# A change to a kernel

A Trainium2 kernel in raw Bass for eight cores. Each change is traced through the code before it is run; then its result is given, and at the end why.

## The inputs

From the reference program:

~~~python
D_MODEL = 1024
BATCH = 8
SEQ = 4096
DEPTH = 4
N_META = 16
N_A_LAYERS = DEPTH // 2
N_B_LAYERS = DEPTH - N_A_LAYERS
RET_HEADS = 4
RET_QK_DIM = D_MODEL // RET_HEADS
RET_V_DIM = 2 * D_MODEL // RET_HEADS
RET_CHUNK = 128
RET_PROJ = 2 * RET_HEADS * RET_QK_DIM + 2 * RET_HEADS * RET_V_DIM
SWA_HEADS = 16
SWA_KV_HEADS = 4
SWA_GROUP = SWA_HEADS // SWA_KV_HEADS
SWA_HEAD_DIM = 64
SWA_WINDOW = 128
FFN_HIDDEN = -(-8 * D_MODEL // (3 * 256)) * 256
RMS_EPS = 1e-6
GN_EPS = 1e-6
kernel_name = "retnet_yoco_swa_sink_alibi_meta_trunk"
def setup_inputs(seed: int = 0) -> dict:
    key = jax.random.key(seed)
    ks = jax.random.split(key, 14)
    resid_scale = (2.0 * DEPTH) ** -0.5
    def nrm(k, shape, fan_in, scale=1.0):
        return jax.random.normal(k, shape, jnp.float32) * (scale * fan_in ** -0.5)
    def gain(k, shape):
        return 1.0 + 0.02 * jax.random.normal(k, shape, jnp.float32)
    return {
        "x": jax.random.normal(ks[0], (BATCH, SEQ, D_MODEL), jnp.float32),
        "meta_tokens": jax.random.normal(ks[1], (N_META, D_MODEL), jnp.float32),
        "mix_norm": gain(ks[2], (DEPTH, D_MODEL)),
        "ffn_norm": gain(ks[3], (DEPTH, D_MODEL)),
        "ret_w_in": nrm(ks[4], (N_A_LAYERS, D_MODEL, RET_PROJ), D_MODEL),
        "ret_w_out": nrm(ks[5], (N_A_LAYERS, RET_HEADS * RET_V_DIM, D_MODEL), RET_HEADS * RET_V_DIM, resid_scale),
        "kv_norm": gain(ks[6], (D_MODEL,)),
        "kv_w": nrm(ks[7], (D_MODEL, 2 * SWA_KV_HEADS * SWA_HEAD_DIM), D_MODEL),
        "swa_w_q": nrm(ks[8], (N_B_LAYERS, D_MODEL, SWA_HEADS * SWA_HEAD_DIM), D_MODEL),
        "swa_w_o": nrm(ks[9], (N_B_LAYERS, SWA_HEADS * SWA_HEAD_DIM, D_MODEL), SWA_HEADS * SWA_HEAD_DIM, resid_scale),
        "swa_sinks": 0.5 * jax.random.normal(ks[10], (N_B_LAYERS, SWA_HEADS), jnp.float32),
        "ffn_w_in": nrm(ks[11], (DEPTH, D_MODEL, 2 * FFN_HIDDEN), D_MODEL),
        "ffn_w_out": nrm(ks[12], (DEPTH, FFN_HIDDEN, D_MODEL), FFN_HIDDEN, resid_scale),
        "final_norm": gain(ks[13], (D_MODEL,)),
    }
~~~

## The kernel

This version passes the check below. Parts that the changes do not touch are left out, as marked.

~~~python
import contextlib
import numpy as np
import concourse.bass as bass
import concourse.mybir as mybir
from concourse.bass_utils import run_bass_kernel_spmd
F32 = mybir.dt.float32
BF16 = mybir.dt.bfloat16
AF = mybir.ActivationFunctionType
ALU = mybir.AluOpType
AX = mybir.AxisListType
D = 1024
SEQ = 4096
NMETA = 16
RH, DK, DV = 4, 256, 512
FH = 2816
NFC = FH // 128
NGRP = 8
RMS_EPS = 1e-6
GN_EPS = 1e-6
BIG = 1.0e30
SLAB = 4096
def slab_plan():
    plan = []
    for l in range(2):
        for h in range(4):
            for w in ("qk", "v", "g"):
                plan.append((("ret", l, w, h), 4096))
        for s in range(4):
            plan.append((("ret", l, "o", s), 4096))
        for s in range(11):
            plan.append((("ffn", l, "in", s), 4096))
        for s in range(8):
            plan.append((("ffn", l, "out", s), NFC * 128))
    for s in range(2):
        plan.append((("kv", 0, "k", s), 2048))
    plan.append((("kv", 0, "v", 0), 2048))
    for l in range(2, 4):
        for s in range(4):
            plan.append((("swa", l, "q", s), 2048))
        for s in range(4):
            plan.append((("swa", l, "o", s), 2048))
        for s in range(11):
            plan.append((("ffn", l, "in", s), 4096))
        for s in range(8):
            plan.append((("ffn", l, "out", s), NFC * 128))
    return plan
PLAN = slab_plan()
SID = {k: i for i, (k, n) in enumerate(PLAN)}
SCOLS = [n for k, n in PLAN]
NSLAB = len(PLAN)
def _b_in(W, cols_list):
    K = W.shape[0] // 128
    out = np.zeros((128, SLAB), np.float32)
    o4 = out[:, : len(cols_list) * K * 128].reshape(128, len(cols_list), K, 128)
    Wr = W.reshape(K, 128, W.shape[1])
    for jj, cols in enumerate(cols_list):
        o4[:, jj] = Wr[:, :, cols].transpose(1, 0, 2)
    return out
def _a_in(W, col0, ncols):
    K = W.shape[0] // 128
    out = np.zeros((128, SLAB), np.float32)
    o3 = out[:, : K * ncols].reshape(128, K, ncols)
    o3[:] = W.reshape(K, 128, W.shape[1])[:, :, col0:col0 + ncols].transpose(1, 0, 2)
    return out
def _b_out(W, dchunks):
    NF = W.shape[0] // 128
    out = np.zeros((128, SLAB), np.float32)
    o4 = out[:, : len(dchunks) * NF * 128].reshape(128, len(dchunks), NF, 128)
    Wr = W.reshape(NF, 128, W.shape[1])
    for ii, dc in enumerate(dchunks):
        o4[:, ii] = Wr[:, :, dc * 128:(dc + 1) * 128].transpose(1, 0, 2)
    return out
def build_slabs(ret_w_in, ret_w_out, kv_w, swa_w_q, swa_w_o, ffn_w_in, ffn_w_out):
    wsl = np.zeros((NSLAB, 128, SLAB), np.float32)
    ar = np.arange(128)
    a64 = np.arange(64)
    for i, (key, n) in enumerate(PLAN):
        kind, l, what, s = key
        if kind == "ret":
            Wi = ret_w_in[l]
            if what == "qk":
# ... lines 82 to 87 left out
            else:
                wsl[i] = _b_out(ret_w_out[l], [2 * s, 2 * s + 1])
        elif kind == "ffn":
            if what == "in":
                cl = []
                for pp in range(2):
                    j = 2 * s + pp
                    cl.append(j * 128 + ar)
                    cl.append(FH + j * 128 + ar)
                wsl[i] = _b_in(ffn_w_in[l], cl)
            else:
# ... lines 99 to 111 left out
C_IDENT = 0
C_XS = 128
C_KS = C_XS + 512
C_MASK = C_KS + 512
C_NDM = C_MASK + 128
C_GCOL = C_NDM + 16
C_SINK = C_GCOL + 80
NCS = C_SINK + 32
C_NDW = NCS
NCW = C_NDW + 272
def ret_consts():
    hh = np.arange(RH, dtype=np.float32)
    lg = np.log1p(-np.exp2(-5.0 - hh)).astype(np.float32)
    return lg
# ... lines 126 to 152 left out
CELL = 64
class Space:
    def __init__(self, nbytes, cell=CELL):
        self.cell = cell
        n = (nbytes + cell - 1) // cell
        self.lw = [None] * n
        self.rd = [None] * n
def _dsz(dt):
    return 2 if dt == BF16 else 4
def cells_of(ap, CELL=CELL):
# ... lines 163 to 166 left out
    free = list(dims[1:])
    if not free:
        runs = [(off, 1)]
    else:
# ... lines 171 to 181 left out
        for st, ct in outer:
            if st == 0:
                continue
            starts = [s + k * st for s in starts for k in range(ct)]
            if len(starts) > 512:
                break
        if len(starts) > 512:
            lo = off
            hi = off + sum(st * (ct - 1) for st, ct in free) + 1
            runs = [(lo, hi - lo)]
        else:
            runs = [(s, blen) for s in starts]
    cells = set()
    for s, ln in runs:
        b0 = s * dsz
# ... lines 197 to 199 left out
def hpush(h, x):
    h.append(x)
    i = len(h) - 1
    while i:
        j = (i - 1) >> 1
        if h[j] <= x:
            break
        h[i] = h[j]
        i = j
    h[i] = x
def hpop(h):
    top = h[0]
    x = h.pop()
    n = len(h)
    if n:
        i = 0
        while True:
            j = 2 * i + 1
            if j >= n:
                break
            if j + 1 < n and h[j + 1] < h[j]:
                j += 1
            if h[j] >= x:
# ... lines 223 to 227 left out
class Op:
    __slots__ = ("eng", "fn", "deps", "who", "inc", "embed", "dur", "prio", "lag", "waits", "end", "start")
class Prog:
    ENGS = ("PE", "ACT", "DVE", "POOL", "SP")
    LAT = {"PE": 0.23, "ACT": 0.12, "DVE": 0.12, "POOL": 0.14, "SP": 0.0}
    def __init__(self, nc, sb_bytes):
        self.nc = nc
        self.ops = []
        self.sp = {"SB": Space(sb_bytes), "PSUM": Space(16384, 2048)}
        self.dram = {}
        self.streams = {k: [] for k in self.ENGS}
        self.cnt = {}
        self.bonus = 0
        self.ninstr = 0
    def _space(self, ap):
        s = str(ap.space)
        return self.sp["PSUM" if "PSUM" in s else "SB"]
    def emit(self, eng, fn, reads=(), writes=(), dr=(), dw=(), chan=None, embed=False, dur=0.1, lag=None):
        n = len(self.ops)
        deps = set()
        racc = []
        wacc = []
        for ap in reads:
            sp = self._space(ap)
            cs = cells_of(ap, sp.cell)
            racc.append((sp, cs))
            lwl = sp.lw
            for c in cs:
                if lwl[c] is not None:
                    deps.add(lwl[c])
        for ap in writes:
            sp = self._space(ap)
            cs = cells_of(ap, sp.cell)
            wacc.append((sp, cs))
            lwl = sp.lw
            rdl = sp.rd
            for c in cs:
                if lwl[c] is not None:
                    deps.add(lwl[c])
                if rdl[c]:
                    deps.update(rdl[c])
        for k in dr:
            st = self.dram.get(k)
            if st and st["lw"] is not None:
                deps.add(st["lw"])
        for k in dw:
            st = self.dram.get(k)
            if st:
                if st["lw"] is not None:
                    deps.add(st["lw"])
                deps.update(st["rd"])
        for sp, cs in racc:
            rdl = sp.rd
            for c in cs:
# ... lines 282 to 284 left out
                else:
                    rd.add(n)
        for sp, cs in wacc:
            lwl = sp.lw
            rdl = sp.rd
            for c in cs:
                lwl[c] = n
                rdl[c] = None
        for k in dr:
            self.dram.setdefault(k, {"lw": None, "rd": set()})["rd"].add(n)
        for k in dw:
            self.dram[k] = {"lw": n, "rd": set()}
        deps.discard(n)
        op = Op()
        op.eng = eng
        op.fn = fn
        op.deps = deps
        op.who = chan if chan is not None else eng
        op.inc = 16 if chan is not None else 1
        op.embed = embed
        op.dur = dur
        op.lag = self.LAT[eng] if lag is None else lag
        op.prio = n - self.bonus
        self.ops.append(op)
        return n
    def schedule(self):
        ops = self.ops
        N = len(ops)
        succ = [[] for _ in range(N)]
        left = [0] * N
        for i, op in enumerate(ops):
            left[i] = len(op.deps)
            for d in op.deps:
                succ[d].append(i)
        ready = [0.0] * N
        pend = {e: [] for e in self.ENGS}
# ... lines 321 to 327 left out
        for _ in range(N):
            best = None
            for e in self.ENGS:
                if avail[e]:
                    t = free[e]
                elif pend[e]:
                    t = max(free[e], pend[e][0][0])
                else:
                    continue
# ... lines 337 to 340 left out
            av = avail[e]
            while pe and pe[0][0] <= t:
                r, p, i = hpop(pe)
                hpush(av, (p, i))
# ... lines 345 to 347 left out
            if op.inc == 16:
                free[e] = t + 0.06
                s = max(t, dma_free)
                dma_free = s + op.dur
                end = dma_free + 2.0 + op.lag
# ... lines 353 to 355 left out
            op.end = end
            order.append(i)
            for j in succ[i]:
                o2 = ops[j]
# ... lines 360 to 365 left out
        self.order = order
        self.makespan = max(o.end for o in ops)
        pos = [None] * N
        cnt = self.cnt
        waited = {k: {} for k in self.ENGS}
        know = {}
        for i in order:
            op = ops[i]
            eng = op.eng
            need = {}
            for d in op.deps:
                p, v = pos[d]
                if p == eng and eng == "PE":
                    continue
                if need.get(p, 0) < v:
# ... lines 381 to 383 left out
            for p, v in sorted(need.items(), key=lambda kv: -know_size(know, kv)):
                if wd.get(p, 0) >= v:
                    continue
                wd[p] = v
                waits.append((p, v))
                kn = know.get((p, v))
                if kn:
# ... lines 391 to 396 left out
            know[(op.who, val)] = dict(wd)
            self.streams[eng].append((op.fn, waits, op.who, op.inc, op.embed))
            self.ninstr += 1 + len(waits)
    def replay(self, eng, e, sems):
        for fn, waits, who, inc, embed in self.streams[eng]:
            ws = list(waits)
            first = ws.pop() if (embed and ws) else None
            for p, v in ws:
                e.wait_ge(sems[p], v)
            ins = fn(e)
            if first is not None:
                ins._wait_ge(sems[first[0]], first[1])
            ins.then_inc(sems[who], inc)
def know_size(know, kv):
    return sum(know.get(kv, {}).values())
class Ring:
    def __init__(self, name, off, size, nchan):
        self.name, self.off, self.size, self.nchan = name, off, size, nchan
        self.pos = 0
        self.k = 0
    def take(self, n):
        if self.pos + n > self.size:
            self.pos = 0
        o = self.off + self.pos
        self.pos += n
        c = self.k % self.nchan
        self.k += 1
        return o, c
def build_program():
    nc = bass.Bass("TRN2", target_bir_lowering=False)
    x_d = nc.dram_tensor("x", [SEQ, D], F32, kind="ExternalInput").ap()
    meta_d = nc.dram_tensor("meta", [NMETA, D], F32, kind="ExternalInput").ap()
    wsl_d = nc.dram_tensor("wsl", [NSLAB, 128, SLAB], F32, kind="ExternalInput").ap()
    cst_d = nc.dram_tensor("cst", [128, NCW], F32, kind="ExternalInput").ap()
    out_d = nc.dram_tensor("out", [SEQ, D], F32, kind="ExternalOutput").ap()
    wsc_d = nc.dram_tensor("wsc", [NSLAB, 128, SLAB], BF16, kind="Internal").ap()
    std_d = nc.dram_tensor("std", [8, 128, 1024], F32, kind="Internal").ap()
    hsp_d = nc.dram_tensor("hsp", [2, 128, 4608], F32, kind="Internal").ap()
    class _A:
        off = 0
    def alloc(nbytes):
        o = (_A.off + 63) // 64 * 64
        _A.off = o + nbytes
        return o
# ... lines 441 to 467 left out
    SB_BYTES = _A.off
    assert SB_BYTES <= 212800, SB_BYTES
    es = contextlib.ExitStack()
    with es:
        ar_t = es.enter_context(nc.sbuf_tensor("arena", [128, SB_BYTES // 4], F32))
        ps_t = es.enter_context(nc.psum_tensor("psarena", [128, 8, 512], F32))
        AR = ar_t[:, :]
        ARB = AR.bitcast(BF16)
        PSF = ps_t[:, :, :].rearrange("p a b -> p (a b)")
        PSB = PSF.bitcast(BF16)
        def f32v(off, n):
            return AR[:, off // 4: off // 4 + n]
        def b16v(off, n):
            return ARB[:, off // 2: off // 2 + n]
        def psf(bank, boff, n):
            s = bank * 512 + boff // 4
            return PSF[:, s:s + n]
        def psb(bank, boff, n):
            s = bank * 1024 + boff // 2
            return PSB[:, s:s + n]
        P = Prog(nc, SB_BYTES + 64)
# ... lines 489 to 500 left out
        epsr = f32v(o_misc + 4, 1)
        xin = [f32v(o_gT + i * 4096, 1024) for i in range(2)]
        ost = [f32v(o_gT + 8192 + i * 4096, 1024) for i in range(2)]
        tt2 = [f32v(o_t + i * 2048, 512) for i in range(2)]
# ... lines 505 to 511 left out
        p_sb = [b16v(o_sm + 2304 + i * 576, 273) for i in range(3)]
        pT = [b16v(o_sm + 4032 + i * 768, 384) for i in range(3)]
        otok = b16v(o_sm + 6336, 1024)
        qT = [b16v(o_q + i * 1024, 512) for i in range(8)]
        class Part:
            pass
        def kvset(okb, ovt):
            s = Part()
            s.okb, s.ovt = okb, ovt
            s.KB = [b16v(okb + k * 1312, 656) for k in range(4)]
            s.Vt = [b16v(ovt + i * 512, 256) for i in range(6)]
            return s
        kv0 = kvset(o_KB, o_Vt)
        kv1 = kvset(o_Sf, o_Sf + 5248)
        Vbd = b16v(o_Vbd, 1024)
        pm4 = [b16v(o_pm4 + i * 128, 64) for i in range(2)]
        sm_i = [0]
        def small(n=1):
            i = sm_i[0]
            sm_i[0] = (i + 1) % 32
            return f32v(o_small + i * 64, n)
        rs16 = [f32v(o_small + (32 + i) * 64, 16) for i in range(2)]
        inv16 = [f32v(o_small + (34 + i) * 64, 16) for i in range(2)]
        h01 = [f32v(o_h01 + dc * W2 * 4, W2) for dc in range(8)]
        h01r = f32v(o_h01, 8 * W2).rearrange("p (d t) -> p d t", d=8)
        rstd01 = f32v(o_rstd, W2)
        xn01 = [b16v(o_xn + dc * W2 * 2, W2) for dc in range(8)]
        xnA = [x[:, 0:512] for x in xn01]
        xnB = [x[:, 512:1024] for x in xn01]
        sqA = [b16v(o_sqA + i * 1024, 512) for i in range(2)]
        sqB = [b16v(o_sqB + i * 1024, 512) for i in range(2)]
        hidA = [b16v(o_RF + i * 1024, 512) for i in range(22)]
        slots = []
        for s in range(3):
            p = Part()
            if s < 2:
                c0 = 16 + s * 512
                p.h = [x[:, c0:c0 + 512] for x in h01]
                p.hr = h01r[:, :, c0:c0 + 512]
                p.rstd = rstd01[:, c0:c0 + 512]
            else:
                p.h = [f32v(o_h2 + dc * 2048, 512) for dc in range(8)]
                p.hr = f32v(o_h2, 4096).rearrange("p (d t) -> p d t", d=8)
                p.rstd = f32v(o_rstd2, 512)
            p.pieces = [(0, 512)]
            slots.append(p)
        hd = Part()
        hd.h = h01
        hd.rstd = rstd01
        hd.pieces = [(0, 400), (400, 784), (784, 1040)]
        mt = Part()
        mt.h = [x[:, 0:16] for x in h01]
        mt.rstd = rstd01[:, 0:16]
        mt.pieces = [(0, 16)]
        xnp = [b16v(o_q + dc * 128, 64) for dc in range(8)]
        def nfree(ap):
            n = 1
            for st, ct in ap.ap[1:]:
                n *= ct
            return n
        def mm(out, lhsT, rhs, start, stop, skip=False):
            n = nfree(rhs)
            dur = max(n * 0.000417 + 0.003, 0.064)
            if skip:
                P.emit("PE", lambda e: e.matmul(out, lhsT=lhsT, rhs=rhs, start=start, stop=stop,
                                                skip_group_check=True), reads=[lhsT, rhs], writes=[out], dur=dur)
            else:
                P.emit("PE", lambda e: e.matmul(out, lhsT=lhsT, rhs=rhs, start=start, stop=stop),
                       reads=[lhsT, rhs], writes=[out], dur=dur)
        def tr(out, in_, ident):
            dur = 0.07 if in_.dtype == BF16 else 0.22
            P.emit("PE", lambda e: e.transpose(out, in_, ident), reads=[in_, ident], writes=[out], dur=dur)
        def act(out, in_, func, bias=None, scale=None, accum=None):
            rd = [in_]
            kw = {}
            dur = 0.17 + nfree(in_) * 0.00083
            if bias is not None:
                kw["bias"] = bias
                if not isinstance(bias, (int, float)):
                    rd.append(bias)
                    dur += 0.08
            if scale is not None:
                kw["scale"] = scale
                if not isinstance(scale, (int, float)):
                    rd.append(scale)
                    dur += 0.08
            wr = [out]
            if accum is not None:
                kw["accum_out"] = accum
                wr.append(accum)
                dur += 0.19
            P.emit("ACT", lambda e: e.activation(out, in_, func, **kw), reads=rd, writes=wr, embed=(accum is None),
                   dur=dur)
        def edur(eng, out, in0, two):
            n = nfree(out)
            if eng == "POOL":
                return 0.17 + n * 0.0019
            if out.dtype == BF16 and in0.dtype == BF16 and not two:
                return 0.16 + n * 0.00048
            return 0.12 + n * 0.0011
        def tt(eng, out, in0, in1, op):
            P.emit(eng, lambda e: e.tensor_tensor(out, in0, in1, op), reads=[in0, in1], writes=[out], embed=True,
                   dur=edur(eng, out, in0, True))
        def ts(eng, out, in0, s1, s2, op0, op1=None):
            rd = [in0] + [s for s in (s1, s2) if s is not None and not isinstance(s, (int, float))]
            dur = edur(eng, out, in0, False)
            if op1 is None:
                P.emit(eng, lambda e: e.tensor_scalar(out, in0, s1, None, op0), reads=rd, writes=[out], embed=True,
                       dur=dur)
            else:
                P.emit(eng, lambda e: e.tensor_scalar(out, in0, s1, s2, op0, op1), reads=rd, writes=[out], embed=True,
                       dur=dur)
        def stt(out, in0, scalar, in1, op0, op1):
            rd = [in0, in1] + ([] if isinstance(scalar, (int, float)) else [scalar])
            P.emit("DVE", lambda e: e.scalar_tensor_tensor(out, in0, scalar, in1, op0, op1), reads=rd, writes=[out],
                   embed=True, dur=edur("DVE", out, in0, True))
        def cp(eng, out, in_):
            if eng == "ACT":
                P.emit("ACT", lambda e: e.copy(out, in_), reads=[in_], writes=[out], embed=True,
                       dur=0.17 + nfree(in_) * 0.00083)
            else:
                P.emit(eng, lambda e: e.tensor_copy(out, in_), reads=[in_], writes=[out], embed=True,
                       dur=edur(eng, out, in_, False))
        def mset(eng, ap, val):
            P.emit(eng, lambda e: e.memset(ap, val), writes=[ap], dur=0.1 + nfree(ap) * 0.0009)
        def dma(eng, out, in_, chan, reads=(), writes=(), dr=(), dw=(), dur=2.0, extra=0.0):
            P.emit(eng, lambda e: e.dma_start(out=out, in_=in_), reads=reads, writes=writes, dr=dr, dw=dw, chan=chan,
                   dur=dur, lag=extra)
        ringM = Ring("m", o_ringM, 32768, 8)
        ringS = Ring("s", o_ringS, 8192, 6)
        converted = set()
        def ring_load(ring, key):
            sid = SID[key]
            n = SCOLS[sid]
            off, c = ring.take(2 * n)
            dst = b16v(off, n)
            if sid not in converted:
                converted.add(sid)
                dma("POOL", dst, wsl_d[sid][:, :n], "%sP%d" % (ring.name, c), writes=[dst], dur=n * 6.4 / 4096)
                dma("SP", wsc_d[sid][:, :n], dst, "%sW%d" % (ring.name, c), reads=[dst], dw=[("wsc", sid)],
                    dur=n * 3.2 / 4096)
            else:
                dma("SP", dst, wsc_d[sid][:, :n], "%sL%d" % (ring.name, c), writes=[dst], dr=[("wsc", sid)],
                    dur=n * 3.6 / 4096)
            return dst
        dma("SP", cst, cst_d[:, 0:NCS], "cst", writes=[cst])
        for i in range(2):
            dma("SP", ndw[i], cst_d[:, C_NDW:C_NDW + 272], "ndw%d" % i, writes=[ndw[i]])
        cp("DVE", ident_b, ident_f)
        mset("DVE", ones_b, 1.0)
        mset("DVE", negh, -0.5)
        mset("DVE", epsr, RMS_EPS)
        lg = ret_consts()
        gC = [float(np.exp(np.float32(lg[h]) * np.float32(128.0))) for h in range(4)]
        gM = [float(np.exp(np.float32(lg[h]) * np.float32(16.0))) for h in range(4)]
        slopes = [float(2.0 ** (-8.0 * (h + 1) / 16.0)) for h in range(16)]
        def stats_chunk(p, sq, dc, pc, bank):
            a, b = pc
            sb = sq[dc % 2][:, 0:b - a]
            act(sb, p.h[dc][:, a:b], AF.Square)
            mm(psf(bank, 0, b - a), ones_b, sb, dc == 0, dc == 7)
            if dc == 7:
                act(p.rstd[:, a:b], psf(bank, 0, b - a), AF.Ln, bias=epsr, scale=1.0 / D)
                act(p.rstd[:, a:b], p.rstd[:, a:b], AF.Exp, scale=-0.5)
        def norm(p, gi, out_list):
            for a, b in p.pieces:
                for dc in range(8):
                    stt(out_list[dc][:, a:b], p.h[dc][:, a:b], gcol[:, gi * 8 + dc:gi * 8 + dc + 1], p.rstd[:, a:b],
                        ALU.mult, ALU.mult)
        def resid(p, sq, i, pc, ps, bank):
            a, b = pc
            P.bonus = 4000
            tt("DVE", p.h[i][:, a:b], p.h[i][:, a:b], ps, ALU.add)
            stats_chunk(p, sq, i, pc, bank)
            P.bonus = 0
        class Rot:
            def __init__(self, banks):
                self.b, self.i = banks, 0
            def __call__(self):
                v = self.b[self.i % len(self.b)]
                self.i += 1
                return v
        t_i = [0]
        def ttile():
            t_i[0] += 1
            return tt2[t_i[0] % 2]
        def load_x(g, p, bufs, rot, eng):
            t0 = (g - 1) * 512
            for c in range(4):
                k = c % len(bufs)
                xi = bufs[k]
                dma(eng, xi, x_d[t0 + c * 128:t0 + (c + 1) * 128, :], "xin%d" % (g * 4 + c & 7), writes=[xi], dur=1.8,
                    extra=0.0 if eng == "SP" else 6.0)
                for half in range(2):
                    b = rot()
                    for q in range(4):
                        dc = half * 4 + q
                        tr(psf(b, q * 512, 128), xi[:, dc * 128:(dc + 1) * 128], ident_f)
                    cp("ACT" if half else "DVE", p.hr[:, half * 4:half * 4 + 4, c * 128:(c + 1) * 128],
                       psf(b, 0, 512).rearrange("p (d t) -> p d t", d=4))
        def load_meta(bank):
            xi = xin[1][0:16, :]
            dma("SP", xi, meta_d[:, :], "xinm", writes=[xi], dur=1.0)
            for dc in range(8):
                tr(psf(bank, dc * 64, 16), xi[:, dc * 128:(dc + 1) * 128], ident_f[0:16, 0:16])
            cp("DVE", h01r[:, :, 0:16], psf(bank, 0, 128).rearrange("p (d t) -> p d t", d=8))
        dR = Rot([0, 1, 2])
        scan_i = [0]
        def retbufs(oqk, ov, osg, ogT, nset, W, nch, omv=None, omg=None):
            r = Part()
            r.qk = [[b16v(oqk + s * 4 * W * 2 + i * W * 2, W) for i in range(4)] for s in range(nset)]
            r.v = [[b16v(ov + (s * nch + i) * 1024, 512) for i in range(nch)] for s in range(nset)]
            r.sg = [[b16v(osg + (s * nch + i) * 1024, 512) for i in range(nch)] for s in range(nset)]
            r.gT = [b16v(ogT + i * W * 2, W) for i in range(16)]
            r.gTr = b16v(ogT, 16 * W).rearrange("p (e t) -> p e t", e=16)
            if omv is not None:
                r.vm = b16v(omv, 512)[0:16, :]
                r.sgm = b16v(omg, 512)[0:16, :]
            return r
        rbA = retbufs(o_RF, o_RF + 8192, o_RF + 16384, o_gT, 2, 512, 4)
        x0 = o_RF
        rbH = retbufs(x0, x0 + 16640, x0 + 16640 + 16384, x0 + 51456, 2, W2, 8,
                      x0 + 16640 + 32768, x0 + 16640 + 33792)
        assert x0 + 51456 + 16 * W2 * 2 <= SB_BYTES
        hidH = [b16v(o_RF + i * W2 * 2, W2) for i in range(22)]
        def scan_out(i, m, o_ps, sgt, gts):
            st6 = small(6)
            mv = small(2)
            rs = small(1)
            nmr = small(1)
            P.emit("DVE", lambda e: e.bn_stats(st6[0:m, :], o_ps), reads=[o_ps], writes=[st6], embed=True, dur=0.69)
            P.emit("DVE", lambda e: e.bn_aggr(mv[0:m, :], st6[0:m, :]), reads=[st6], writes=[mv], embed=True, dur=0.18)
            ts("POOL", rs[0:m, :], mv[0:m, 1:2], GN_EPS, 4.0, ALU.add, ALU.mult)
            tt("POOL", rs[0:m, :], rs[0:m, :], negh[0:m, :], ALU.pow)
            ts("POOL", nmr[0:m, :], mv[0:m, 0:1], rs[0:m, :], -1.0, ALU.mult, ALU.mult)
            ob = onb[i % 2][0:m, :]
            gt = gated[i % 2][0:m, :]
            act(ob, o_ps, AF.Identity, bias=nmr[0:m, :], scale=rs[0:m, :])
            tt("POOL", gt, ob, sgt, ALU.mult)
            for ec in range(4):
                tr(psb(7, ec * 2 * m, m), gt[:, ec * 128:(ec + 1) * 128], ident_b[0:m, 0:m])
            cp("DVE", gts, psb(7, 0, 4 * m).rearrange("p (e t) -> p e t", e=4))
        def retention(l, p, xn, rb, chunks, meta, first, last, banks):
            norm(p, l, xn)
            def scan(h):
                pr = h % 2
                sidx = l * 4 + h
                S2 = Sf[pr]
                psS = PSF[:, 5 * 512:7 * 512]
                qk = rb.qk[pr]
                if meta:
                    i = scan_i[0]
                    scan_i[0] += 1
                    par = i % 2
                    for dck in range(2):
                        mm(psf(3, 0, 16)[0:16, :], qk[2 + dck][:, 0:16], qk[dck][:, 0:16], dck == 0, dck == 1)
                    for dck in range(2):
                        tr(psb(3, 1024 + dck * 256, 128)[0:16, :], qk[2 + dck][:, 0:16], ident_b)
                    tt("DVE", smT[par][0:16, 0:16], psf(3, 0, 16)[0:16, :], maskT[0:16, 0:16], ALU.mult)
                    ts("DVE", kz[par][0:16, :], psb(3, 1024, 256)[0:16, :], gM[h], None, ALU.mult)
                    o_ps = psf(4, 0, 512)[0:16, :]
                    mm(o_ps, smT[par][0:16, 0:16], rb.vm, True, True)
                    for dck in range(2):
                        mm(psf(5 + dck, 0, 512), kz[par][0:16, dck * 128:(dck + 1) * 128], rb.vm, True, True)
                    cp("DVE", S2, psS)
                    scan_out(i, 16, o_ps, rb.sgm, rb.gTr[:, h * 4:h * 4 + 4, 0:16])
                elif not first:
                    dma("ACT", S2, std_d[sidx], "sfl%d" % pr, writes=[S2], dr=[("std", sidx)], dur=1.8)
                sb_i = h * 4
                cp("ACT", Sbf[sb_i % 2], S2)
                nchk = len(chunks)
                for c in range(nchk):
                    i = scan_i[0]
                    scan_i[0] += 1
                    par = i % 2
                    cc = slice(chunks[c], chunks[c] + 128)
                    q2 = [qk[0][:, cc], qk[1][:, cc]]
                    k2 = [qk[2][:, cc], qk[3][:, cc]]
                    sc = psf(3, 0, 128)
                    for dck in range(2):
                        mm(sc, k2[dck], q2[dck], dck == 0, dck == 1)
                    for dck in range(2):
                        tr(psb(3, 1024 + dck * 256, 128), k2[dck], ident_b)
                    tt("DVE", smT[par], sc, maskT, ALU.mult)
                    ts("DVE", kz[par], psb(3, 1024, 256), gC[h], None, ALU.mult)
                    o_ps = psf(4, 0, 512)
                    sb = Sbf[(sb_i + c) % 2]
                    vc = rb.v[pr][c]
                    mm(o_ps, smT[par], vc, True, False)
                    mm(o_ps, q2[0], sb[:, 0:512], False, False)
                    mm(o_ps, q2[1], sb[:, 512:1024], False, True)
                    if c < nchk - 1 or not last:
                        for dck in range(2):
                            mm(psf(5 + dck, 0, 512), kz[par][:, dck * 128:(dck + 1) * 128], vc, True, True)
                        stt(S2, S2, gC[h], psS, ALU.mult, ALU.add)
                        if c < nchk - 1:
                            cp("ACT", Sbf[(sb_i + c + 1) % 2], S2)
                        else:
                            dma("ACT", std_d[sidx], S2, "sfs%d" % pr, reads=[S2], dw=[("std", sidx)], dur=1.8)
                    scan_out(i, 128, o_ps, rb.sg[pr][c], rb.gTr[:, h * 4:h * 4 + 4, cc])
            for h in range(4):
                pr = h % 2
                slab = ring_load(ringM, ("ret", l, "qk", h)).rearrange("p (j k c) -> p j k c", j=4, k=8)
                for jj in range(4):
                    sc = (xs if jj < 2 else ks)[h]
                    for a, b in p.pieces:
                        ps = psf(dR(), 0, b - a)
                        for kc in range(8):
                            mm(ps, slab[:, jj, kc, :], xn[kc][:, a:b], kc == 0, kc == 7)
                        m = 16 if (meta and a == 0) else 0
                        if m:
                            tt("DVE", rb.qk[pr][jj][:, 0:16], ps[:, 0:16], sc[:, 0:16], ALU.mult)
                        nc_ = (b - a - m) // 128
                        tt("DVE", rb.qk[pr][jj][:, a + m:b].rearrange("p (c t) -> p c t", c=nc_),
                           ps[:, m:b - a].rearrange("p (c t) -> p c t", c=nc_),
                           sc.unsqueeze(1).to_broadcast([128, nc_, 128]), ALU.mult)
                slab = ring_load(ringM, ("ret", l, "v", h)).rearrange("p (k c) -> p k c", k=8)
                toks = ([(0, 16, rb.vm, rb.sgm)] if meta else []) + \
                    [(c0, 128, rb.v[pr][c], rb.sg[pr][c]) for c, c0 in enumerate(chunks)]
                for c0, m, vt, sgt in toks:
                    ps = psf(dR(), 0, 512)[0:m, :]
                    for kc in range(8):
                        mm(ps, xn[kc][:, c0:c0 + m], slab[:, kc, :], kc == 0, kc == 7)
                    cp("ACT", vt, ps)
                slab = ring_load(ringM, ("ret", l, "g", h)).rearrange("p (k c) -> p k c", k=8)
                for c0, m, vt, sgt in toks:
                    ps = psf(dR(), 0, 512)[0:m, :]
# ... lines 839 to 841 left out
                    act(t, ps, AF.Tanh, scale=0.5)
                    stt(sgt, t, 1.0, ps, ALU.add, ALU.mult)
                P.bonus = 600
                scan(h)
                P.bonus = 0
            for s in range(4):
                slab = ring_load(ringM, ("ret", l, "o", s)).rearrange("p (i e c) -> p i e c", i=2, e=16)
                for ii in range(2):
                    i = s * 2 + ii
                    for (a, b), bank in zip(p.pieces, banks):
# ... lines 852 to 854 left out
                        resid(p, sqA, i, (a, b), ps, bank)
        def ffn(l, p, xn, hid, sq, banks):
            dF = Rot([0, 1, 2, 3])
            norm(p, 4 + l, xn)
            for s in range(11):
                slab = ring_load(ringM, ("ffn", l, "in", s)).rearrange("p (j k c) -> p j k c", j=4, k=8)
                for pp in range(2):
                    j = 2 * s + pp
                    for a, b in p.pieces:
# ... lines 864 to 871 left out
                        act(t, pg, AF.Tanh, scale=0.5)
                        stt(t, t, 1.0, pg, ALU.add, ALU.mult)
                        stt(hid[j][:, a:b], t, 0.5, pu, ALU.mult, ALU.mult)
                        P.bonus = 0
            dO = Rot([0, 1, 2])
            for i in range(8):
                slab = ring_load(ringM, ("ffn", l, "out", i)).rearrange("p (f c) -> p f c", f=NFC)
                for (a, b), bank in zip(p.pieces, banks):
                    ps = psf(dO(), 0, b - a)
# ... lines 881 to 883 left out
        def kvproj(g, p, kv, prev):
            rot = Rot([4, 5, 6, 7])
            if g == 1:
                for k in range(4):
                    mset("POOL", kv.KB[k], 0.0)
                mset("POOL", b16v(kv.ovt, 6 * 256), 0.0)
                mset("POOL", Vbd, 0.0)
                mset("POOL", b16v(o_q, 8 * 64), 0.0)
                norm(mt, 8, [x[:, 48:64] for x in xnp])
            else:
                for k in range(4):
                    cp("POOL", kv.KB[k][:, 16:144], prev.KB[k][:, 528:656])
                    if prev is not kv:
                        cp("POOL", kv.KB[k][:, 0:16], prev.KB[k][:, 0:16])
                cp("POOL", kv.Vt[1], prev.Vt[5])
            norm(p, 8, xnB)
            for s in range(2):
# ... lines 901 to 913 left out
            if g == 1:
                for h4 in range(4):
                    M = 16 * h4 + 16
                    ps = psf(rot(), 0, 256)
                    for kc in range(8):
                        mm(ps[0:M, :], xnp[kc][:, 64 - M:64], slab[:, kc, :], kc == 0, kc == 7)
                    dst = Vbd.rearrange("p (k f) -> p k f", k=4)[0:M, :, h4 * 64:(h4 + 1) * 64]
                    cp("ACT", dst, ps[0:M, :].rearrange("p (k d) -> p k d", k=4))
            for c in range(4):
                ps = psf(rot(), 0, 256)
# ... lines 924 to 927 left out
        def swa(l, g, p, kv):
# ... lines 929 to 940 left out
            for n in range(4):
# ... lines 942 to 944 left out
                if nb == 0:
                    mset("POOL", ndw[0][:, 16:144], -BIG)
                elif nb == 2:
                    cp("POOL", ndw[0][:, 16:144], ndw[1][:, 16:144])
                ts("POOL", ndw[bp][:, 0:16], ndm0, float(-128 * nb), None, ALU.add)
                for h in range(16):
                    i = at_i[0]
# ... lines 952 to 958 left out
                    mm(sps[:, 16:272], qT[j][pl, qc], KB[kvh][pl, 16 + n * 128:16 + n * 128 + 256], True, True)
                    cp("POOL", s_sb[s2][:, 272:273], sinks[:, b * 16 + h:b * 16 + h + 1])
                    stt(s_sb[s2][:, 0:272], ndw[bp], slopes[h], sps, ALU.mult, ALU.add)
                    negm = small(1)
                    rsum = rs16[bp][:, h:h + 1]
                    P.emit("DVE", lambda e, o=negm, a=s_sb[s2]: e.tensor_reduce(o, a, AX.X, ALU.max, negate=True),
                           reads=[s_sb[s2]], writes=[negm], embed=True, dur=0.44)
                    act(p_sb[k3], s_sb[s2], AF.Exp, bias=negm, scale=1.0, accum=rsum)
                    cp("POOL", pm4[kvh % 2][:, (h % 4) * 16:(h % 4) * 16 + 16], p_sb[k3][:, 0:16])
                    tr(psb(6, 256, 128), p_sb[k3][:, 16:144], ident_b)
                    tr(psb(6, 512, 128), p_sb[k3][:, 144:272], ident_b)
# ... lines 970 to 979 left out
                    if h % 8 == 7:
                        hb = h // 8
                        iv = inv16[bp][:, hb * 8:hb * 8 + 8]
                        P.emit("DVE", lambda e, o=iv, a=rs16[bp][:, hb * 8:hb * 8 + 8]: e.reciprocal(o, a),
                               reads=[rs16[bp]], writes=[inv16[bp]], embed=True, dur=0.2)
                        tt("DVE", otok[:, hb * 512:(hb + 1) * 512].rearrange("p (h d) -> p h d", h=8),
                           psf(7, 0, 512).rearrange("p (h d) -> p h d", h=8),
                           iv.unsqueeze(2).to_broadcast([128, 8, 64]), ALU.mult)
                for jq in range(2):
                    for jj in range(4):
                        jx = jq * 4 + jj
                        tr(psb(6, jj * 256, 128), otok[:, jx * 128:(jx + 1) * 128], ident_b)
                    dst = b16v(o_q + jq * 4 * 1024, 4 * 512).rearrange("p (e t) -> p e t", e=4)[:, :, qc]
                    cp("DVE", dst, psb(6, 0, 512).rearrange("p (e t) -> p e t", e=4))
            rot = Rot([4, 5, 6])
            for s in range(4):
# ... lines 996 to 1002 left out
        def final(g, p):
            t0 = (g - 1) * 512
            norm(p, 9, p.h)
            rot = Rot([4, 5, 6, 7])
            for c in range(4):
                o4 = ost[c % 2]
                for half in range(2):
# ... lines 1010 to 1013 left out
                    cp("ACT" if half else "DVE", o4[:, half * 512:(half + 1) * 512], psf(b, 0, 512))
                dma("SP", out_d[t0 + c * 128:t0 + (c + 1) * 128, :], o4, "ost%d" % (c % 2), reads=[o4], dur=1.8)
        def spill(g, p):
            k = g % 2
            dma("ACT", hsp_d[k][:, 0:4096].rearrange("p (d t) -> p d t", d=8), p.hr, "hs0", reads=p.h, dw=[("h", k)],
                dur=6.2)
            dma("ACT", hsp_d[k][:, 4096:4608], p.rstd, "hs1", reads=[p.rstd], dw=[("r", k)], dur=0.9)
        def unspill(g, p):
            k = g % 2
            dma("ACT", p.hr, hsp_d[k][:, 0:4096].rearrange("p (d t) -> p d t", d=8), "hl0", writes=p.h, dr=[("h", k)],
                dur=6.2)
            dma("ACT", p.rstd, hsp_d[k][:, 4096:4608], "hl1", writes=[p.rstd], dr=[("r", k)], dur=0.9)
        hin = [f32v(o_gT + 8192 + i * 4096, 1024) for i in range(8)]
        load_meta(7)
        rotH = Rot([0, 1, 2, 3])
        load_x(1, slots[0], hin[0:4], rotH, "SP")
        load_x(2, slots[1], hin[4:8], rotH, "SP")
        for pc, bank in zip(hd.pieces, (4, 5, 6)):
            for dc in range(8):
# ... lines 1033 to 1035 left out
        for l in range(2):
            retention(l, hd, xn01, rbH, hchunks, True, True, False, (4, 5, 6))
            if l == 1:
                load_x(3, slots[2], [f32v(o_q + i * 4096, 1024) for i in range(2)], Rot([7]), "SP")
            ffn(l, hd, xn01, hidH, sqA, (4, 5, 6))
            if l == 1:
                for dc in range(8):
# ... lines 1043 to 1045 left out
        for g in range(3, NGRP + 1):
# ... lines 1047 to 1050 left out
            swa(2, g - 2, pb, kv0)
            ffn(0, pa, xnA, hidA, sqA, (3,))
            ffn(2, pb, xnB, hidA, sqB, (3,))
            retention(1, pa, xnA, rbA, achunks, False, False, lastg, (3,))
            swa(3, g - 2, pb, kv0)
            if lastg:
                unspill(g - 1, pc_)
            else:
                load_x(g + 1, pc_, xin, Rot([4, 5]), "ACT")
                for dc in range(8):
                    stats_chunk(pc_, sqB, dc, (0, 512), 6)
            ffn(1, pa, xnA, hidA, sqA, (3,))
            if not lastg:
                spill(g, pa)
                unspill(g - 1, pa)
                ffn(3, pb, xnB, hidA, sqB, (3,))
                final(g - 2, pb)
                a, b, c = c, a, b
        kvproj(7, pc_, kv0, kv0)
        swa(2, 7, pc_, kv0)
        ffn(3, pb, xnA, hidA, sqA, (3,))
        final(6, pb)
        kvproj(8, pa, kv1, kv0)
        swa(2, 8, pa, kv1)
        ffn(2, pc_, xnA, hidA, sqA, (3,))
        swa(3, 7, pc_, kv0)
        ffn(2, pa, xnA, hidA, sqA, (3,))
        swa(3, 8, pa, kv1)
        ffn(3, pc_, xnA, hidA, sqA, (3,))
        final(7, pc_)
        ffn(3, pa, xnA, hidA, sqA, (3,))
        final(8, pa)
        P.schedule()
        names = set(P.cnt.keys())
        sems = {}
        for nm in sorted(names):
            sems[nm] = es.enter_context(nc.semaphore("s_" + nm))
# ... lines 1088 to 1090 left out
        def _(e):
            P.replay("SP", e, sems)
            for nm, v in final_waits:
                e.wait_ge(sems[nm], v)
        @block.tensor
        def _(e):
            P.replay("PE", e, sems)
        @block.scalar
        def _(e):
            P.replay("ACT", e, sems)
        @block.vector
        def _(e):
            P.replay("DVE", e, sems)
        @block.gpsimd
        def _(e):
            P.replay("POOL", e, sems)
    return nc, P
def make_in_maps(inputs):
    wsl = build_slabs(np.asarray(inputs["ret_w_in"], np.float32), np.asarray(inputs["ret_w_out"], np.float32),
                      np.asarray(inputs["kv_w"], np.float32), np.asarray(inputs["swa_w_q"], np.float32),
                      np.asarray(inputs["swa_w_o"], np.float32), np.asarray(inputs["ffn_w_in"], np.float32),
                      np.asarray(inputs["ffn_w_out"], np.float32))
    cst = build_consts(np.asarray(inputs["mix_norm"], np.float32), np.asarray(inputs["ffn_norm"], np.float32),
                       np.asarray(inputs["kv_norm"], np.float32), np.asarray(inputs["final_norm"], np.float32),
                       np.asarray(inputs["swa_sinks"], np.float32))
    x = np.asarray(inputs["x"], np.float32)
    meta = np.ascontiguousarray(np.asarray(inputs["meta_tokens"], np.float32))
    return [{"x": np.ascontiguousarray(x[b]), "meta": meta, "wsl": wsl, "cst": cst} for b in range(x.shape[0])]
def kernel(**inputs):
    in_maps = make_in_maps(inputs)
    nc, _ = build_program()
    res = run_bass_kernel_spmd(nc, in_maps, core_ids=list(range(8)))
    return np.stack([np.asarray(r["out"], np.float32) for r in res.results], axis=0)
~~~

## The check

Each version is built for the chip and then run in the instruction-level simulator with its race detector on. The run must end, and the outputs must be finite and agree with the reference within bounds. A version can fail by a data race, a semaphore race, a deadlock, NaN or inf, wrong values, a read of memory that it has not written, or a refusal by the build. The simulator fills memory that was never written with NaN and refuses most reads of bytes that still belong to an earlier tile.

## Change 1, to the kernel above

~~~diff
--- before.py
+++ after.py
@@ -639,20 +639,36 @@
                    dur=dur, lag=extra)
         ringM = Ring("m", o_ringM, 32768, 8)
         ringS = Ring("s", o_ringS, 8192, 6)
-        converted = set()
+        ld_i = [0]
+        cv_k = [0]
+        cv_q = []
+        head_slabs = [i for i, (k, n) in enumerate(PLAN) if k[0] in ("ret", "ffn") and k[1] < 2]
+        rest_slabs = [i for i, (k, n) in enumerate(PLAN) if not (k[0] in ("ret", "ffn") and k[1] < 2)]
+        AHEAD = 6
+        nh, nr = len(head_slabs), len(rest_slabs)
+        done = 0
+        for i in range(nh):
+            cv_q.append((head_slabs[i], max((i - 1) // 2, i - AHEAD, 0)))
+            while done < (i + 1 - AHEAD) * nr // (nh - AHEAD):
+                cv_q.append((rest_slabs[done], max(0, i - AHEAD)))
+                done += 1
+        assert done == nr
+        def convert(sid, k, deps):
+            n = SCOLS[sid]
+            dma("POOL", wsc_d[sid][:, :n], wsl_d[sid][:, :n], "cv%d" % (k % 8), dr=deps, dw=[("wsc", sid)],
+                dur=n * 6.4 / 4096)
         def ring_load(ring, key):
             sid = SID[key]
             n = SCOLS[sid]
             off, c = ring.take(2 * n)
+            while cv_q and cv_q[0][1] <= ld_i[0]:
+                s0, at = cv_q.pop(0)
+                convert(s0, cv_k[0], [("ld", at - 1)] if at > 0 else ([("xl", 7)] if cv_k[0] else []))
+                cv_k[0] += 1
             dst = b16v(off, n)
-            if sid not in converted:
-                converted.add(sid)
-                dma("POOL", dst, wsl_d[sid][:, :n], "%sP%d" % (ring.name, c), writes=[dst], dur=n * 6.4 / 4096)
-                dma("SP", wsc_d[sid][:, :n], dst, "%sW%d" % (ring.name, c), reads=[dst], dw=[("wsc", sid)],
-                    dur=n * 3.2 / 4096)
-            else:
-                dma("SP", dst, wsc_d[sid][:, :n], "%sL%d" % (ring.name, c), writes=[dst], dr=[("wsc", sid)],
-                    dur=n * 3.6 / 4096)
+            dma("SP", dst, wsc_d[sid][:, :n], "%sL%d" % (ring.name, c), writes=[dst], dr=[("wsc", sid)],
+                dw=[("ld", ld_i[0])], dur=n * 3.6 / 4096)
+            ld_i[0] += 1
             return dst
         dma("SP", cst, cst_d[:, 0:NCS], "cst", writes=[cst])
         for i in range(2):
@@ -700,7 +716,8 @@
             for c in range(4):
                 k = c % len(bufs)
                 xi = bufs[k]
-                dma(eng, xi, x_d[t0 + c * 128:t0 + (c + 1) * 128, :], "xin%d" % (g * 4 + c & 7), writes=[xi], dur=1.8,
+                dma(eng, xi, x_d[t0 + c * 128:t0 + (c + 1) * 128, :], "xin%d" % (g * 4 + c & 7), writes=[xi],
+                    dw=[("xl", (g - 1) * 4 + c)], dur=1.8,
                     extra=0.0 if eng == "SP" else 6.0)
                 for half in range(2):
                     b = rot()
~~~

### Trace

1. Hunks in order.
 - Hunk 1 removes `converted` and adds the counters `ld_i` and `cv_k`, the queue `cv_q`, the lists `head_slabs` and `rest_slabs`, and `AHEAD = 6`. The new `convert` is a POOL DMA from `wsl_d` (fp32 DRAM) to `wsc_d` (bf16 DRAM) on semaphores `cv0..cv7`.
 - In `ring_load`, the two-DMA first use (`P` and `W` channels) goes. Every load becomes an SP DMA from `wsc_d` on channel `L`, with the new DRAM key `("ld", n)`.
 - Hunk 2 gives the `load_x` DMA a write key `("xl", (g-1)*4+c)`.

2. Queue sizes. `head_slabs`: two layers of 12 + 4 + 11 + 8 = 35 give nh = 70. `rest_slabs`: 3 + 2*(4+4+11+8) = 57, so nr = 57. At i = 69 the inner bound is (69+1-6)*57//64 = 57, so `assert done == nr` holds.

3. Is each slab converted before its first load? Head i has `at = max((i - 1) // 2, i - 6, 0)`, which never exceeds i. By hand: heads 0, 1, 2 get 0, heads 3 and 4 get 1, heads 5 and 6 get 2, heads 7 and 8 get 3, head 11 gets 5, head 12 gets 6, head 69 gets 63. An entry behind the queue front can have a smaller `at`, as rest 0 has 1 behind head 7 with 3, but never one that holds a head past its load. The rest slabs are all queued by load 63. The head loads follow `PLAN` order: qk, v, g per head, then o, then ffn in and out, layer 0 then layer 1. Each load's `dr=[("wsc", sid)]` therefore finds a writer. No unwritten DRAM is read.

4. Are the new keys defined when looked up? `("xl", 7)` is written by `load_x(2, ...)` at c = 3, which runs before `retention(0, ...)`. `("ld", at - 1)` belongs to a load already emitted, since `at <= ld_i[0]` at the pop. A conversion waits only on earlier ops, so the dependency graph has no cycle.

5. Is the DMA legal? It moves [128, n] from fp32 to bf16, DRAM to DRAM, issued by POOL. The Trainium skill's DMA page ties a casting DMA to the GpSimd queue, and that is where it is issued. No SBUF operand is involved. Twenty-eight P and W channels go and eight `cv` channels come, so the semaphore count shrinks.

6. Ring slots. A load writes `dst`, and `emit` makes it wait for every earlier reader of those cells. The `L` channels are unchanged in numbering. A ringM load of 8192 bytes reuses its slot after 4 loads. The channel repeats after 8, by which time the earlier load has been read by PE. Ring reuse is ordered.

7. The `cv` semaphores. `"cv%d" % (k % 8)` puts conversions k and k+8 on one semaphore. What makes conversion k land before k+8 is issued? `emit` uses `chan` only for `op.who` and `op.inc`; it adds no dependency between ops of one channel. The `dr` edge, `("ld", at - 1)` or, for heads 1 and 2, `("xl", 7)`, is the only throttle, apart from other waits on POOL. Parts of `schedule` are left out, but its printed wait loop walks `op.deps` and nothing keyed by channel.

8. First trips. Heads 0 to 7 take k = 0 to 7. At i = 7 the bound is 2*57//64 = 1, so rest 0 takes k = 8 on `cv0`, behind `("ld", 0)`. Load 0 waits for head 0, so that reuse is ordered. Head 8 takes k = 9 on `cv1` and waits for load 2; load 2 waits for head 2, while head 1 is covered only if POOL has already waited on load 1 for head 5 or 6. Rest 1 takes k = 10 on `cv2` and depends only on load 1, while `cv2`'s previous user is head 2, which load 1 does not cover. This one may be saved by the order in which the scheduler places other POOL ops.

9. Middle trip. After i = 24 the rest count is 19*57//64 = 16, so head 25 is k = 41. After i = 25 it is 20*57//64 = 17, so one rest slab is k = 42 and head 26 is k = 43, on `cv3`. After i = 29 it is 24*57//64 = 21, so head 30 is k = 51, also on `cv3`. Head 30 has `at` = 24 and waits for load 23, which needs conversion 23 and the PE readers of an older slot. Nothing in that chain needs conversion 26, which is waited for by load 26.

10. Can another POOL wait cover head 26? Loads 16 to 34 belong to the first `ffn`. Its printed lines compute on ACT and DVE, and parts of it, its tail among them, are left out. The `scan_out` POOL ops belong to retention, whose loads are 0 to 15. Conversions 27 to 29 wait for loads 20 to 22, and the rest slabs among them for no later load. None reaches load 26.

11. Does POOL queue order cover it? The skill's DMA page says that nothing orders DMAs across the 16 engines. It also says that with two DMAs in flight on one semaphore the later one's early engine increments can fill the count, so that a wait passes before the first has landed. Load 26 on SP waits for `cv3` at conversion 26's count, and that can be met in part by +1s of conversion 30. The load may then read `wsc_d` rows not yet written.

12. How general is it? In steady state about 1.89 conversions are queued per head, and a head conversion waits for a load seven heads back, so some 13 conversions can be outstanding on 8 semaphores. The rest slabs make it worse, since no load waits for them until the group loop.

13. Last trip. Head 69 waits for load 62. The conversion eight places earlier lies about four heads back, past load 62, so the same gap holds.

14. Weighing. Order of conversion, operand legality, ring reuse and deadlock all close. The open fault is the reuse of `cv0..cv7` with more than one conversion in flight, with no wait between the two increments. A DRAM race on `wsc_d` would only follow from that same wait being met early, so the semaphore race is met first. The forecast is a semaphore race on a `cv` channel. The doubt lies in the unprinted lines of `schedule` and in whether the detector takes one queue's completions as ordered.

Verdict before the run: it fails with a semaphore race (chance of passing: 24 in 100).

### Result

The version failed with a semaphore race.

~~~text
SemaphoreRace: Pool (I-67646) increments semaphore 107:s_cv2 from 16 to 32 and is not ordered after SP (I-62)'s wait for it >= 16, which can be met by Pool (I-67638) (incremented it to 16) and also by this update: on hardware the wait may pass after either.
~~~

## Trying a fix

Step 8 found it: I-67638 and I-67646 are, very likely, head 2 (k = 2) and rest 1 (k = 10) on `cv2`, and SP I-62 is load 2's wait for 16. Each conversion must wait for its channel's previous one; a `dw` key per channel supplies that for all eight.

~~~diff
--- before.py
+++ after.py
@@ -656,6 +656,6 @@
         def convert(sid, k, deps):
             n = SCOLS[sid]
-            dma("POOL", wsc_d[sid][:, :n], wsl_d[sid][:, :n], "cv%d" % (k % 8), dr=deps, dw=[("wsc", sid)],
-                dur=n * 6.4 / 4096)
+            dma("POOL", wsc_d[sid][:, :n], wsl_d[sid][:, :n], "cv%d" % (k % 8), dr=deps,
+                dw=[("wsc", sid), ("cv", k % 8)], dur=n * 6.4 / 4096)
         def ring_load(ring, key):
             sid = SID[key]
~~~

`emit` makes conversion k + 8 depend on the last writer of `("cv", k % 8)`, conversion k, so each increment follows those that any wait has counted. The edge points backward, so no cycle arises, and no semaphore or SBUF byte is added. The remaining risk is a hidden second race: Pool now waits on `mL` and `xin` channels too. The readers that order ring reuse should cover the `mL` channels, so a pass is likely. Chance of passing: 82 in 100.

The patched version passed the check.

The run confirms that the reported race is gone and that no second one shows in the check; the patched version was not run on a chip. The patch cures the fault. It leaves at most eight conversions in flight, where the change let more overlap, and a wait for one can hold later Pool work. "Each conversion must wait for its channel's previous one" is too strong: an increment ordered after the wait that counts the earlier conversion, or, for some of the conversions, a semaphore of its own, would also do. The pair was named as very likely, since it rests on left-out scheduling lines.

## Why change 1 failed

The rule for a wait for at least a count: an increment that a wait did not count is safe if it is ordered after that wait or after the increments it counted, and, where the wait can also be met by it, races if after neither.

Before the change, the `P` DMAs wrote ring slots through `writes=[dst]` and the `W` DMAs read them, so slot reuse ordered a channel's reuse. A DRAM-to-DRAM conversion touches no slot.

A chip could be harmed: the Trainium skill's DMA page says two DMAs in flight on one semaphore can fill the count before the first has landed, so a load could read stale `wsc_d`. Not run.

The trace in hindsight. The forecast was right and so was its cause. Steps 7 and 8 decided it: no dependency between ops of one channel, and a pair on `cv2` that step 8 left open as one that "may be saved by the order in which the scheduler places other POOL ops"; the message fits that pair, so it was very likely not saved. One clause of step 8 is false: that head 1 is covered "only if POOL has already waited on load 1". Head 8's conversion waits for load 2, and if load 1 stands before load 2 in the SP queue, as is likely from the order of their conversions, SP has already passed load 1's wait on `cv1` when load 2 lands. An increment ordered after that wait is safe. This does not help `cv2`, because rest 1 depends only on load 1. The numbers of step 9 for heads 26 and 30 (k = 43 and 51, load 23) recount correctly. Steps 7 and 10 leaned on left-out lines of `schedule` and `ffn`. The result settles the doubt about the detector: it did not take one queue's completions as ordered. The patched version's pass fits the same cause, since it adds only the per-channel dependency that step 7 found missing.

To carry over. When DMAs move from ring-slot channels to a small rotating set of semaphores, check for each reuse that the later DMA depends on the earlier DMA's completion or on something issued after the wait on it; the semaphore index alone orders nothing.
